# A change to a kernel

A Trainium2 kernel in Tile. Each change is traced through the code before it is run; then its result is given, and at the end why.

## The inputs

From the reference program:

~~~python
D_MODEL = 1024
BATCH = 1
SEQ = 2048
DEPTH = 2
GRID_W = 64
CTX_LEN = 256
D_CHUNK = D_MODEL // 4
D_ATTN = D_MODEL // 2
D_LRU = D_MODEL // 4
D_MIX = D_CHUNK + D_ATTN + D_LRU
CHUNK = 128
A_GROUPS = 4
A_GDIM = D_CHUNK // A_GROUPS
HEAD_DIM = 64
N_HEADS = D_ATTN // HEAD_DIM
N_KV_HEADS = N_HEADS // 4
GQA_GROUP = N_HEADS // N_KV_HEADS
D_KV = N_KV_HEADS * HEAD_DIM
Q_BLOCK = 128
ROPE_THETA = 10000.0
LRU_BLOCKS = 4
LRU_BDIM = D_LRU // LRU_BLOCKS
CONV_W = 4
LRU_C = 8.0
N_DIR = 2
IN_SPLITS = (D_CHUNK, D_CHUNK, D_CHUNK,
             D_ATTN, D_KV, D_KV, D_ATTN,
             D_LRU, D_LRU)
IN_OFFSETS = tuple(int(s) for s in np.cumsum(IN_SPLITS)[:-1])
D_IN = int(sum(IN_SPLITS))
ALPHA = (2.0 * DEPTH) ** 0.25
BETA = (8.0 * DEPTH) ** -0.25
LN_EPS = 1e-6
RMS_EPS = 1e-6
kernel_name = "hybrid_parallel_groups_dit_block"
_first_inputs = setup_inputs
_narrow_inputs = setup_inputs
~~~

The reference program's inputs, by name, type and shape:

~~~text
x: float32 [1, 2048, 1024]
c: float32 [1, 1024]
ctx: float32 [1, 256, 1024]
c_ctx: float32 [1024]
w_ada: float32 [2, 1024, 3072]
b_ada: float32 [2, 3072]
w_in: float32 [2, 1024, 2560]
a_norm_g: float32 [2, 256]
a_norm_b: float32 [2, 256]
a_ws: float32 [2, 4, 128, 128]
a_bs: float32 [2, 4, 128]
q_norm_g: float32 [2, 64]
k_norm_g: float32 [2, 64]
conv_w: float32 [2, 4, 256]
conv_b: float32 [2, 256]
lru_wr: float32 [2, 2, 4, 64, 64]
lru_br: float32 [2, 2, 256]
lru_wi: float32 [2, 2, 4, 64, 64]
lru_bi: float32 [2, 2, 256]
lru_lam: float32 [2, 2, 256]
w_o: float32 [2, 1024, 1024]
ln_g: float32 [2, 1024]
ln_b: float32 [2, 1024]
~~~

## The kernel

This version passes the check below. Parts that the changes do not touch are left out, as marked.

~~~python
import math
from contextlib import ExitStack
from types import SimpleNamespace
import concourse.bass as bass
import concourse.tile as tile
from concourse import mybir
from concourse._compat import with_exitstack
F32 = mybir.dt.float32
F16 = mybir.dt.float16
BF16 = mybir.dt.bfloat16
I32 = mybir.dt.int32
AF = mybir.ActivationFunctionType
OP = mybir.AluOpType
AX = mybir.AxisListType.X
PSUM = bass.MemoryType.PSUM
DRAM = bass.MemoryType.DRAM
D = 1024
KC = 8
SEQ = 2048
CTX = 256
TB = 256
NB = 1 + SEQ // TB
NKT = (CTX + SEQ) // 128
D_IN = 2560
ALPHA = (2.0 * 2) ** 0.25
LN_EPS = 1e-6
RMS_EPS = 1e-6
WS = 256.0
CS = 2.0 ** 6
HS = 0.5 / WS
GC = 0.044715
GT = math.sqrt(2.0 / math.pi)
def rows_bcast(src, n, parts=128):
    return bass.AP(tensor=src.tensor, offset=src.offset, ap=[[0, parts], [1, n]])
class Router:
    def __init__(self, open_pool, groups):
        self.by = {}
        for i, tags in enumerate(groups):
            pool = open_pool(i)
            for t in tags.split():
                self.by[t] = pool
    def tile(self, shape, dtype, name, tag=None, bufs=None):
        kw = {} if bufs is None else {"bufs": bufs}
        return self.by[tag or name].tile(shape, dtype, name=name, tag=tag or name, **kw)
# ... lines 45 to 50 left out
):
    nc = tc.nc
    DEPTH = w_in.shape[0]
    V, S, G, T = nc.vector, nc.scalar, nc.gpsimd, nc.tensor
    cst = ctx.enter_context(tc.tile_pool(name="cst", bufs=1))
    dr = ctx.enter_context(tc.tile_pool(name="dr", bufs=1, space=DRAM))
    idF = cst.tile([128, 128], F32, name="idF")
    idH = cst.tile([128, 128], F16, name="idH")
    nhalf = cst.tile([128, 32], F32, name="nhalf")
    vs = cst.tile([128, KC, 4], F16, name="vs")
    sel = cst.tile([4, 2], F32, name="sel")
    adaT = [[cst.tile([128, KC, 2], F32, name=f"adaT{l}{j}") for j in range(2)] for l in range(DEPTH)]
    gate_d = [dr.tile([2, D], F32, name=f"gate_d{l}") for l in range(DEPTH)]
    x1_d = dr.tile([SEQ, D], F32, name="x1_d")
    c1_d = dr.tile([CTX, D], F32, name="c1_d")
    KK = cst.tile([128, 2, NKT, 128], F16, name="KK")
    KB = cst.tile([65, 2, NKT, 128], F16, name="KB")
    VX = cst.tile([128, NKT, 2, 130], F16, name="VX")
    MZ = [cst.tile([128, 2, 65], F16, name=f"MZ{i}") for i in range(3)]
    def rsq(pool, dst, src, scale, eps, n):
        t = pool.tile([128, n], F32, name="rsq_t", tag=f"rsq{n}", bufs=2)
        G.tensor_scalar(t, src, scale, eps, op0=OP.mult, op1=OP.add)
        G.tensor_tensor(dst, t, nhalf[:, :n], op=OP.pow)
    def consts_late():
        V.memset(nhalf, -0.5)
        V.tensor_copy(idH, idF)
        V.memset(VX[:, :, :, 128:129], 1.0)
        for m in MZ:
            V.memset(m, 0.0)
        G.memset(KB[64:65], 1.0)
    def ada_start():
        with tc.tile_pool(name="c0", bufs=1) as p, tc.tile_pool(name="c0p", bufs=1, space=PSUM) as pp:
            craw = p.tile([16, 128], F32, name="craw")
# ... lines 84 to 86 left out
            for j in range(2):
                bt = p.tile([4, D], F32, name=f"bt{j}")
# ... lines 89 to 91 left out
            iot = p.tile([128, 128], I32, name="iot")
# ... lines 93 to 96 left out
            def load():
                j, k = len(ws) // KC, len(ws) % KC
                ws.append(p.tile([128, D], F32, name="wada", tag="wada", bufs=6))
                nc.sync.dma_start(ws[-1], w_ada[0, k * 128:(k + 1) * 128, j * D:(j + 1) * D])
            for _ in range(6):
                load()
            accs = [pp.tile([4, 2, 512], F32, name=f"acc{j}") for j in range(2)]
            rows = [bt.rearrange("p (a b) -> p a b", b=512) for bt in bts]
            def row(j, n):
                V.scalar_tensor_tensor(rows[j][:, n], accs[j][:, n], 1.0 / (CS * WS), rows[j][:, n],
                                       op0=OP.mult, op1=OP.add)
            def turn(j):
                tp = pp.tile([128, KC, 2], F32, name=f"tp{j}")
                for k in range(KC):
                    T.matmul(tp[:, k], rows[j][:, k // 4, k % 4 * 128:(k % 4 + 1) * 128], sel, start=True, stop=True)
                tps.append(tp)
            def split(i):
                w = ws[i].rearrange("p (a b) -> p a b", b=512)
                wh = p.tile([128, 2, 512], F16, name="wadh", tag="wadh", bufs=3)
                wl = p.tile([128, 2, 512], F16, name="wadl", tag="wadl", bufs=3)
                S.activation(wh, w, AF.Copy, scale=WS)
                V.scalar_tensor_tensor(wl, w, WS, wh, op0=OP.mult, op1=OP.subtract)
                if len(ws) < 2 * KC:
                    load()
                return wh, wl
            parts = [split(0)]
            S.activation(craw, craw, AF.Silu)
            cps = pp.tile([128, 2, KC], F32, name="cps")
            T.transpose(cps.rearrange("p i k -> p (i k)"), craw, idF[:16, :16])
            vcs = p.tile([128, KC, 2], F32, name="vcs")
# ... lines 127 to 148 left out
    GRP = {"uv": (0, 512), "ag": (512, 512), "kv": (1024, 512), "bg": (1536, 512), "cc": (2048, 512)}
    def load_w(l, g, pool, stage):
        c0, w = GRP[g]
        wh = pool.tile([128, KC, w], F16, name=f"wh_{g}")
        wl = pool.tile([128, KC, w], F16, name=f"wl_{g}")
# ... lines 154 to 163 left out
    def open_ahead(l):
        def op(i):
            return wst.enter_context(tc.tile_pool(name=f"pre{l}_{i}", bufs=1, side="right", reuse_waits="tile"))
        pre[l] = Router(op, ["wh_cc wl_cc", "xhp xlp",
                             "gqk gsw ang anb lwh lwl wsh wsl pc pch sp t0 t1 t2 t3"][:3])
    def setup(l, stile, ptile, q):
# ... lines 170 to 177 left out
        gqk = K.gqk = pool.tile([128, 2, 64], F32, "gqk")
        q.dma_start(gqk[:, 0], rows_bcast(q_norm_g[l], 64))
        q.dma_start(gqk[:, 1], rows_bcast(k_norm_g[l], 64))
        K.ang = pool.tile([128, 256], F32, "ang")
        q.dma_start(K.ang, rows_bcast(a_norm_g[l], 256))
        K.anb = pool.tile([128, 256], F32, "anb")
# ... lines 184 to 190 left out
        pc = K.pc = pool.tile([128, 26], F32, "pc")
        V.tensor_copy(pc, tps[:, 0:26])
        K.bs = pc[:, 22:26]
        K.pch = pool.tile([128, 8], F32, "pch")
# ... lines 195 to 197 left out
        gsw = K.gsw = pool.tile([128, 2, 2, 2, 16], F32, "gsw")
# ... lines 199 to 202 left out
        sp = K.sp = pool.tile([128, 4], F32, "sp")
        t0, t1, t2, t3 = (pool.tile([128, 4], F32, f"t{i}") for i in range(4))
# ... lines 205 to 207 left out
        V.tensor_scalar(t1, t0, 2.0, None, op0=OP.add)
        V.reciprocal(t1, t1)
        V.tensor_tensor(t1, t1, t0, op=OP.mult)
        V.tensor_tensor(t2, t1, t1, op=OP.mult)
# ... lines 212 to 217 left out
        V.tensor_tensor(t3, t3, t1, op=OP.mult)
        V.tensor_scalar(t3, t3, 2.0, None, op0=OP.mult)
        V.tensor_scalar(t0, pc[:, 0:4], -1.0, 0.0, op0=OP.mult, op1=OP.max)
        V.tensor_tensor(t3, t3, t0, op=OP.add)
        V.tensor_scalar(sp, t3, 8.0, None, op0=OP.mult)
# ... lines 223 to 225 left out
        wsh = K.wsh = pool.tile([128, 4, 128], F16, "wsh")
        V.tensor_copy(wsh.rearrange("p g q -> p (g q)"), wsp)
        wsl = K.wsl = pool.tile([128, 4, 128], F16, "wsl")
        V.tensor_tensor(wsl.rearrange("p g q -> p (g q)"), wsp, wsh.rearrange("p g q -> p (g q)"),
                        op=OP.subtract)
        lwh = K.lwh = pool.tile([128, 2, 2, 2, 128], F16, "lwh")
        lwl = K.lwl = pool.tile([128, 2, 2, 2, 128], F16, "lwl")
# ... lines 233 to 244 left out
    Wt = [{} for _ in range(DEPTH)]
    def pump(gens, n):
        while n and gens:
            try:
                next(gens[0])
                n -= 1
            except StopIteration:
                gens.pop(0)
    def layer(l):
        last = l == DEPTH - 1
        x_src = x[0] if l == 0 else x1_d
        c_src = ctxt[0] if l == 0 else c1_d
        x_dst = out[0] if last else x1_d
        QSd = [dr.tile([128, 8, TB], F16, name=f"QSd{l}_{b}") for b in range(NB)]
        SBd = [dr.tile([128, 2, 512], F32, name=f"SBd{l}_{b}") for b in range(NB)]
        YAd = [dr.tile([128, 2, 2, TB], F16, name=f"YAd{l}_{b}") for b in range(NB)]
        YCd = [dr.tile([128, 2, 2, TB], F16, name=f"YCd{l}_{b}") for b in range(NB)]
        LRd = [dr.tile([4, 128, 2, TB], F32, name=f"LRd{l}_{b}") for b in range(NB)]
        full = lambda b: b > 0 or not last
        ysc = lambda b: 2.0 ** -4 if b else 2.0 ** -8
        lp = lctx.enter_context(tc.tile_pool(name=f"lp{l}", bufs=1))
        hbl = [None, None]
        hbc = lp.tile([128, 2], F32, name="hbc")
        def z_phase():
            st = ExitStack()
            def op(i):
                return st.enter_context(tc.tile_pool(name=f"z{l}_{i}", bufs=1, reuse_waits="tile"))
            def pop(i):
                return st.enter_context(tc.tile_pool(name=f"zps{l}_{i}", bufs=1, space=PSUM, reuse_waits="tile"))
# ... lines 274 to 277 left out
            K = SET[l]
# ... lines 279 to 281 left out
            def stage():
                t = stg[cnt[0] % len(stg)]
                cnt[0] += 1
                return zp.tile([128, 512], F32, name="wf", tag=t, bufs=dep.get(t, 1))
            early = []
            def first_stage():
                if not early:
                    tag = "wl_kv" if cnt[0] else "wh_kv"
                    cnt[0] = 1 - cnt[0]
                    early.append(zp.tile([128, 4, 512], F32, name="wfe", tag=tag))
                    early.extend(early[0][:, i] for i in range(4))
                    early.pop(0)
                return early.pop(0)
            def ada_rest():
# ... lines 296 to 298 left out
                def ld(i):
                    l2, j, h, k = items[i]
                    ws.append(zp.tile([128, 512], F32, name="wga", tag="xm", bufs=2))
                    c0 = j * D + h * 512
                    nc.sync.dma_start(ws[-1], w_ada[l2, k * 128:(k + 1) * 128, c0:c0 + 512])
                def bias(l2, j, h):
                    row = zp.tile([4, 512], F32, name="grow", tag="grow")
                    V.memset(row, 0.0)
                    c0 = j * D + h * 512
                    nc.sync.dma_start(row[0:2], rows_bcast(b_ada[l2, c0:c0 + 512], 512, 2))
                    return row
                def fin(l2, j, h, row):
                    if j < 2:
                        tp = pp.tile([128, 4, 2], F32, name="gtr", tag="tr", bufs=2)
                        for k in range(4):
                            T.matmul(tp[:, k], row[:, k * 128:(k + 1) * 128], sel, start=True, stop=True)
                        V.tensor_scalar(adaT[l2][j][:, 4 * h:4 * h + 4], tp, float(j), None, op0=OP.add)
                    else:
                        ps = pp.tile([2, 512], F32, name="gsu", tag="tr", bufs=2)
                        T.matmul(ps, sel, row, start=True, stop=True)
                        V.tensor_copy(row[0:2], ps)
                        nc.sync.dma_start(gate_d[l2][:, h * 512:(h + 1) * 512], row[0:2])
                ld(0)
                yield
                for i in range(len(items) + 1):
# ... lines 324 to 326 left out
                    if i:
                        l2, j, h, k = items[i - 1]
                        w = parts.pop(0)
                        if k == 0:
                            acc = pp.tile([4, 512], F32, name="gtp", tag="zps", bufs=4)
# ... lines 332 to 338 left out
                    if i < len(items):
                        w = zp.tile([128, 2, 512], F16, name="wgh", tag="wgh")
# ... lines 341 to 348 left out
            W = Wt[l]
            rxb = [None] * NB
            hfl = [None, None]
            def lru(b):
                n = TB
                rx = rxb[b]
                xr = zp.tile([128, 2, n], F32, name="xr", tag="xr")
# ... lines 356 to 362 left out
                xrh = zp.tile([128, 2, n], F16, name="xrh", tag="xrh")
                V.tensor_copy(xrh, xr)
                xrl = zp.tile([128, 2, n], F16, name="xrl", tag="xrl")
# ... lines 366 to 368 left out
                rr = zp.tile([128, 2, 2, n], F32, name="gt0", tag="gt0")
                iv = []
                for d in range(2):
                    ig = zp.tile([128, 2, n], F32, name="gt1", tag="gt1", bufs=2)
                    for gi in range(2):
                        ps = pp.tile([128, 2, n], F32, name="gps", tag="zc", bufs=2)
# ... lines 375 to 391 left out
                av = zp.tile([128, 2, 2, n], F32, name="lra", tag="lra")
                S.activation(av, rr, AF.Exp, scale=-1.0)
                for d in range(2):
                    th = zp.tile([128, 2, n], F32, name="th", tag="th")
# ... lines 396 to 399 left out
                for d in range(2):
                    a, bx = av[:, d], iv[d]
                    G.tensor_tensor(bx, rr[:, d], bx, op=OP.mult)
                    if d == 0:
                        h = rr[:, 0]
                        hc = zp.tile([128, 2], F32, name="hc", tag="hc", bufs=2)
# ... lines 406 to 425 left out
            IW = 1.0 / WS
# ... lines 427 to 429 left out
            def start(g):
                if next(g, 0) is None:
                    side.append(g)
            def tick():
                pump(late, 2 if l else 4)
                for g in list(side):
                    if next(g, 0) == 0:
                        side.remove(g)
            def prep(b):
# ... lines 439 to 441 left out
                def xload(h):
                    for t in range(2):
                        xt = zp.tile([128, 512], F32, name="xn", tag="xn", bufs=4 if l == 0 else 2)
                        nc.sync.dma_start(xt, src[t * 128:(t + 1) * 128, h * 512:(h + 1) * 512])
                        xn[t, h] = xt
                xload(0)
                yield
                xh = zp.tile([128, KC, n], F16, name="xh", tag="xh", bufs=2)
                xl = zp.tile([128, KC, n], F16, name="xl", tag="xl", bufs=2)
                if l == 0:
                    yield
                for k2 in range(KC // 2):
# ... lines 454 to 456 left out
                    tr = pp.tile([128, 2, n], F32, name="tr", tag="tr", bufs=2)
                    xm = zp.tile([128, 2, n], F32, name="xm", tag="xm", bufs=2)
# ... lines 459 to 470 left out
            def nat(xT_b, t, g, c0=0):
# ... lines 472 to 474 left out
                ps = pp.tile([128, 512], F32, name="zps", tag="zps", bufs=4)
                ts = slice(t * 128, (t + 1) * 128)
                for k in range(KC):
# ... lines 478 to 480 left out
                    if t:
                        pump(fm, 1)
                    if k == 4:
                        pump(rest, 1)
                return ps
            def gmlp(b, uv, sag):
                mv = zp.tile([128, 2, 2], F32, name="mv", tag="mv")
                for t in range(2):
                    s6 = zp.tile([128, 6], F32, name="s6", tag="s6", bufs=2)
                    V.bn_stats(s6, uv[:, t, 256:512])
                    V.bn_aggr(mv[:, t], s6)
                rv = zp.tile([128, 2], F32, name="rv", tag="rv")
# ... lines 493 to 499 left out
                vhl = zp.tile([128, 2, 2, 256], F16, name="vhl", tag="vhl")
# ... lines 501 to 506 left out
                ga = pp.tile([128, 4, 2, 64], F32, name="ga", tag="zps", bufs=4)
# ... lines 508 to 518 left out
                yt = pp.tile([128, 2, n], F32, name="yt", tag="tr", bufs=2)
# ... lines 520 to 522 left out
                ya = zp.tile([128, 2, 2, n], F16, name="ya", tag="vhl")
# ... lines 524 to 526 left out
            def heads(b, qk, ss):
                h0 = 0 if full(b) else 8
                nh = 10 - h0
                rs = zp.tile([128, 2, 10], F32, name="rs", tag="rs")
                rt = zp.tile([128, 2, 10], F32, name="rt", tag="rt")
# ... lines 532 to 534 left out
                if full(b):
                    QS = zp.tile([128, 8, n], F16, name="QS", tag="QS")
                kcs, qcs = [], []
                for t in range(2):
# ... lines 539 to 541 left out
                    t1 = zp.tile([128, 10, 64], F32, name="t1", tag="t1")
# ... lines 543 to 546 left out
                    else:
                        rp = zp.tile([128, 2, 64], F32, name="rp", tag="rp")
                        r0 = (b - 1) * TB + t * 128
                        nc.sync.dma_start(rp, rope[r0:r0 + 128])
                        ct = zp.tile([128, 2, 64], F32, name="ct", tag="ct")
                        G.tensor_tensor(ct, rp[:, 0:1].to_broadcast([128, 2, 64]), K.gqk, op=OP.mult)
                        sn = zp.tile([128, 2, 64], F32, name="sn", tag="sn")
                        G.tensor_tensor(sn, rp[:, 1:2].to_broadcast([128, 2, 64]),
                                        K.gsw.rearrange("p a h s f -> p a (h s f)"), op=OP.mult)
                        t2 = zp.tile([128, 10, 64], F32, name="t2", tag="t2")
# ... lines 557 to 567 left out
                    kc = zp.tile([128, 2, 3, 64], F16, name="kc", tag="kc", bufs=2)
# ... lines 569 to 571 left out
                    if full(b):
                        qc = zp.tile([128, 8, 2, 64], F16, name="qc", tag="qc", bufs=2)
# ... lines 574 to 576 left out
                yield
                if b < NB - 1:
                    yield
                for t in range(2):
# ... lines 581 to 584 left out
                    kp = pp.tile([128, 2, 2, 128], F16, name="kp", tag="tr", bufs=2)
# ... lines 586 to 590 left out
                    if full(b):
                        qp = pp.tile([128, 8, 128], F16, name="qp", tag="tr", bufs=2)
# ... lines 593 to 595 left out
                if full(b):
                    nc.sync.dma_start(QSd[b], QS)
                if b == NB - 1:
                    fm.append(first_max(QS))
            def first_max(QS):
                keys = KK[:, 0].rearrange("p a b -> p (a b)")
                zm = zp.tile([128, 2, 5], F32, name="zm", tag="zm")
                nk = CTX + SEQ
                for i in range((nk + 511) // 512):
                    k0 = 512 * i
                    w = min(512, nk - k0)
                    for t in range(2):
                        yield
                        ps = pp.tile([128, 512], F32, name="zms", tag="tr", bufs=2)
# ... lines 610 to 612 left out
            def block(b, bi):
                xh, xl = xTb = xT.pop(b)
                if bi + 1 < NB and border[bi + 1] not in queued:
                    queue(bi + 1)
                rx = zp.tile([128, 2, n + 3], F32, name="rx", tag="rx", bufs=2)
                rxb[b] = rx
                qk = [zp.tile([128, 10, 64], F32, name=f"qk{t}", tag="qk", bufs=2) for t in range(2)]
                ss = zp.tile([128, 2, 10], F32, name="ss", tag="ss")
                sag = None
                def conv_in(cc):
                    wh, wl = W["cc"]
                    ps = pp.tile([128, n], F32, name="cps", tag="zc", bufs=2)
                    cs = slice(cc * 128, (cc + 1) * 128)
                    for k in range(KC):
                        T.matmul(ps, wh[:, k, cs], xh[:, k], start=(k == 0), stop=False)
                        T.matmul(ps, wh[:, k, cs], xl[:, k], start=False, stop=False)
                        T.matmul(ps, wl[:, k, cs], xh[:, k], start=False, stop=(k == KC - 1))
                        if k == 4:
                            pump(rest, 1)
                    return ps
                def sec_rx():
# ... lines 634 to 638 left out
                    else:
                        V.tensor_copy(rx[:, :, 0:2], rxb[b - 1][:, :, n:n + 2])
                        V.tensor_copy(rxb[b - 1][:, :, n + 2:n + 3], rx[:, :, 2:3])
                    if b == 0 or b == NB - 1:
                        V.memset(rx[:, :, n + 2:n + 3], 0.0)
                    if bi == 1:
                        pump(sets, 100)
                        start(lru(0))
                    if b >= 2 and (bi != 2 or full(0)):
                        start(lru(b - 1))
                    tick()
                def sec_rg():
                    sg = zp.tile([128, 2, n], F32, name="sg", tag="sbg")
                    for cc in range(2):
                        if cc and b == NB - 1:
                            pump(hd, 1)
                        ps = conv_in(2 + cc)
                        S.activation(sg[:, cc], ps, AF.Tanh, scale=HS)
                        V.scalar_tensor_tensor(sg[:, cc], sg[:, cc], 1.0, ps, op0=OP.add, op1=OP.mult)
                    nc.sync.dma_start(LRd[b][1], sg)
                    tick()
                def sec_ag():
                    nonlocal sag
                    sag = zp.tile([128, 2, 256], F32, name="sag", tag="sag", bufs=2)
                    for t in range(2):
                        ps = nat(xTb, t, "ag")
                        S.activation(sag[:, t], ps[:, 0:256], AF.Tanh, scale=HS)
                        V.scalar_tensor_tensor(sag[:, t], sag[:, t], 1.0, ps[:, 0:256], op0=OP.add, op1=OP.mult)
                        S.copy(qk[t][:, 0:4].rearrange("p a b -> p (a b)"), ps[:, 256:512])
                        tick()
                    if bi == 2 and not full(0):
                        start(lru(b - 1))
                def sec_kv():
                    pump(late, 100)
                    h0 = 0 if full(b) else 8
                    for t in range(2):
# ... lines 675 to 683 left out
                        sq = zp.tile([128, 10, 64], F32, name="sq", tag="t1")
# ... lines 685 to 690 left out
                def sec_uv():
                    uv = zp.tile([128, 2, 512], F32, name="uv", tag="uv")
                    for t in range(2):
                        ps = nat(xTb, t, "uv")
                        S.activation(uv[:, t], ps, AF.Square, scale=IW * math.sqrt(GC))
                        V.scalar_tensor_tensor(uv[:, t], uv[:, t], 1.0, ps, op0=OP.add, op1=OP.mult)
                        S.activation(uv[:, t], uv[:, t], AF.Tanh, scale=IW * GT)
                        V.scalar_tensor_tensor(uv[:, t], uv[:, t], 1.0, ps, op0=OP.add, op1=OP.mult)
                        tick()
                    start(gmlp(b, uv, sag))
                    if b == NB - 1:
                        start(lru(b))
                def sec_bg():
                    for t in range(2):
                        sbg = zp.tile([128, 512], F32, name="sbg", tag="th" if t and b < NB - 1 and (full(0) or bi != 2) else "sbg")
                        ps = nat(xTb, t, "bg")
                        S.activation(sbg, ps, AF.Tanh, scale=HS)
                        V.scalar_tensor_tensor(sbg, sbg, 1.0, ps, op0=OP.add, op1=OP.mult)
                        nc.sync.dma_start(SBd[b][:, t], sbg)
                        tick()
                if not full(b):
                    todo = (sec_rx, sec_kv)
                elif b < NB - 1:
                    todo = (sec_rx, sec_rg, sec_ag, sec_kv, sec_uv, sec_bg)
                else:
                    todo = (sec_rx, sec_ag, sec_kv, sec_uv, sec_rg, sec_bg)
                for sec in todo:
                    sec()
            queued = set()
            def queue(*bis):
                def chain():
                    for i in bis:
                        for _ in prep(border[i]):
                            yield
                queued.update(border[i] for i in bis)
                start(chain())
            border = list(range(NB)) if full(0) else [1, 0] + list(range(2, NB))
            with tc.manual_schedule(engines={nc.tensor.engine}):
                if border[0] in xpre:
                    xT[border[0]] = xpre.pop(border[0])
                else:
                    pump([prep(border[0])], 100)
                if l == 0:
                    pump([load_w(l, "cc", pre[l], stage)], 100)
                    sets.append(setup(l, lambda sh, dt, nm: zp.tile(sh, dt, nm, tag="xm", bufs=2),
                                      lambda sh, dt, nm: pp.tile(sh, dt, nm, tag="tr", bufs=2), nc.scalar))
# ... lines 737 to 739 left out
                if l == 0:
                    pump(late, 14)
                    start(sets[0])
                else:
                    pump(late, 8 + 2)
                for bi, b in enumerate(border):
                    if l == 0 and bi == 1:
                        rest.append(ada_rest())
                    block(b, bi)
                    while bi + 1 < NB and border[bi + 1] not in xT:
                        tick()
                while side:
                    tick()
                pump(fm, 100)
                pump(rest, 1000)
            st.close()
        def att_phase():
            st = ExitStack()
            def op(i):
                return st.enter_context(tc.tile_pool(name=f"a{l}_{i}", bufs=1, reuse_waits="tile"))
            def pop(i):
                return st.enter_context(tc.tile_pool(name=f"aps{l}_{i}", bufs=1, space=PSUM, reuse_waits="tile"))
# ... lines 762 to 764 left out
            OH = p.tile([128, KC, D], F16, name="OH")
            OL = p.tile([128, KC, D], F16, name="OL")
            gB = p.tile([128, 2, D], F32, name="gB")
            lng = p.tile([128, D], F32, name="lng")
            lnb = p.tile([128, D], F32, name="lnb")
            PE, DV, PO = range(3)
            vt = [0.0, 0.0, 0.0]
            def use(e, cost):
                vt[e] = max(vt[e], vt[PE]) + cost
            def less_busy(cv, cg, bias=0.0):
                v = max(vt[DV], vt[PE]) + cv + bias <= max(vt[PO], vt[PE]) + cg
                use(DV if v else PO, cv if v else cg)
                return V if v else G
            def lru_back(p):
                items = [(b, cc) for b in ([0] if full(0) else []) + list(range(NB - 1, 0, -1)) for cc in range(2)]
                lrs = {}
                def ld(b, cc):
                    lr = lrs[b, cc] = p.tile([128, 4, TB], F32, name="lr", tag="lr", bufs=3)
                    na = 4 if b else 3
                    nc.sync.dma_start(lr[:, 0:na], LRd[b][0:na, :, cc].rearrange("a p t -> p a t"))
                ld(*items[0])
                ld(*items[1])
                n, hbs, ycs = len(items), {}, {}
                yield
                yield
                for i in range(n + 3):
                    if 0 <= i - 3:
                        b, cc = items[i - 3]
                        hb, yc = hbs.pop((b, cc)), ycs.pop((b, cc))
                        V.scalar_tensor_tensor(yc[:, 1], hb, ysc(b) * HS, yc[:, 0], op0=OP.mult, op1=OP.subtract)
                        use(DV, 0.33)
                        nc.sync.dma_start(YCd[b][:, :, cc], yc)
                    if 0 <= i - 2 < n:
                        b, cc = items[i - 2]
                        yc = ycs[b, cc] = p.tile([128, 2, TB], F16, name="yc", tag="yc", bufs=4)
                        S.activation(yc[:, 0], hbs[b, cc], AF.Copy, scale=ysc(b) * HS)
                    if 0 <= i - 1 < n:
                        b, cc = items[i - 1]
                        lr, hb = lrs.pop((b, cc)), hbs[b, cc]
                        G.tensor_tensor(hb, lr[:, 0], hb if b else lr[:, 2], op=OP.add)
                        G.tensor_tensor(hb, hb, lr[:, 1], op=OP.mult)
                        use(PO, 1.4)
                    if i + 2 < n:
                        ld(*items[i + 2])
                    if i < n:
                        b, cc = items[i]
                        lr = lrs[b, cc]
                        hb = hbs[b, cc] = p.tile([128, TB], F32, name="hb", tag="hb", bufs=4)
                        if b:
                            V.tensor_tensor_scan(hb[:, ::-1], lr[:, 2, ::-1], lr[:, 3, ::-1], hbl[cc],
                                                 op0=OP.mult, op1=OP.add)
                            if b > 1:
                                hc = p.tile([128, 1], F32, name="hbk", tag=f"hbk{cc}", bufs=2)
                                V.tensor_copy(hc, hb[:, 0:1])
                                hbl[cc] = hc
                            use(DV, 0.4)
                    yield
            def wo_prep():
                wfs = {}
                def ld(k):
                    wfs[k] = p.tile([128, D], F32, name="wof", tag="xw", bufs=2)
                    nc.sync.dma_start(wfs[k], w_o[l, k * 128:(k + 1) * 128])
                ld(0)
                ld(1)
                for _ in range(6):
                    yield
                for k in range(KC):
                    S.activation(OH[:, k], wfs[k], AF.Copy, scale=WS)
                    yield
                    for q in range(2):
                        qs = slice(q * 512, (q + 1) * 512)
                        V.scalar_tensor_tensor(OL[:, k, qs], wfs[k][:, qs], WS, OH[:, k, qs], op0=OP.mult, op1=OP.subtract)
                        use(DV, 0.6)
                        yield
                    if k + 2 < KC:
                        ld(k + 2)
                    if k == 2:
                        nc.sync.dma_start(gB[:, 0], rows_bcast(gate_d[l][0], D))
                    if k == 3 and full(0):
                        nc.sync.dma_start(gB[:, 1], rows_bcast(gate_d[l][1], D))
                    if k == 4:
                        nc.sync.dma_start(lng, rows_bcast(ln_g[l], D))
                    if k == 5:
                        nc.sync.dma_start(lnb, rows_bcast(ln_b[l], D))
                G.tensor_scalar(gB[:, 0], gB[:, 0], 2.0 ** -4, 1.0, op0=OP.mult, op1=OP.mult)
                use(PO, 1.0)
            cuts = (0, 0, 1, 2, 4, 6, 8, 8)
            units = []
            for b in range(NB - 1, 0, -1) if last else (8, 7, 6, 1, 2, 3, 4, 5):
                for h in range(8):
                    units.append((b, h))
                    if b == 1 and full(0):
                        units += [(0, i) for i in range(cuts[h], cuts[min(h + 1, 7)])]
            blk, sbs, yas = {}, {}, {}
            def load(b):
                QS = p.tile([128, 8, TB], F16, name="aQS", tag="aQS", bufs=2)
                nc.sync.dma_start(QS, QSd[b])
                QB = p.tile([65, 8, TB], F16, name="aQB", tag="aQB", bufs=2)
                nc.sync.dma_start(QB[0:64], QSd[b][0:64])
                blk[b] = (QS, QB)
            def load_sb(b):
                sb = p.tile([128, 2, 512], F32, name="asb", tag="asb", bufs=2)
                nc.sync.dma_start(sb, SBd[b])
                sbs[b] = sb
            def load_ya(b):
                ya = p.tile([128, 2, 2, TB], F16, name="aya", tag="aya", bufs=2)
                nc.sync.dma_start(ya, YAd[b])
                yc = p.tile([128, 2, 2, TB], F16, name="ayc", tag="ayc", bufs=2)
                nc.sync.dma_start(yc, YCd[b])
                yas[b] = (ya, yc)
            def maxp(u):
                b, h = units[u]
                QS, QB = blk[b]
                kv = h // 4
                nk = CTX + SEQ if b else CTX
                mz = MZ[u % 3]
                for t in range(2 if u else 0):
                    pm = p.tile([128, 5], F32, name="pm", tag="pm", bufs=4)
                    i = 0
                    for k0 in range(0, nk, 512):
                        w = min(512, nk - k0)
                        ps = pp.tile([128, 512], F32, name="sps", tag="sps", bufs=3)
# ... lines 887 to 898 left out
                mp = pp.tile([65, TB], F32, name="mp", tag="sps", bufs=3)
# ... lines 900 to 902 left out
            def prep_ahead(l2, b, pool):
                xh = pool.tile([128, KC, TB], F16, name="xhp")
                xl = pool.tile([128, KC, TB], F16, name="xlp")
                for t in range(2):
                    ts = slice(t * 128, (t + 1) * 128)
                    xt = p.tile([128, D], F32, name="pxn", tag="pxn")
# ... lines 909 to 912 left out
                    for q in range(2):
                        tr = pp.tile([128, 4, 128], F32, name="ptr", tag="sps", bufs=3)
                        xm = p.tile([128, 4, 128], F32, name="pxm", tag="pxm")
# ... lines 916 to 924 left out
                        G.tensor_scalar(xh[:, ks, ts], xm, 1.0, 1.0, op0=OP.mult, op1=OP.mult)
                        use(PO, 0.5)
                        yield
                        V.tensor_tensor(xl[:, ks, ts], xm, xh[:, ks, ts], op=OP.subtract)
                        use(DV, 0.6)
                        yield
                xpre[b] = (xh, xl)
            def load_w_ahead(l2, g, pool):
                c0, w = GRP[g]
                wh = pool.tile([128, KC, w], F16, name=f"wh_{g}")
                wl = pool.tile([128, KC, w], F16, name=f"wl_{g}")
                Wt[l2][g] = (wh, wl)
                ws = {}
                def ld(k):
                    ws[k] = p.tile([128, 512], F32, name="wfp", tag="wad", bufs=3)
                    nc.sync.dma_start(ws[k], w_in[l2, k * 128:(k + 1) * 128, c0:c0 + w])
                ld(0)
                ld(1)
                for k in range(KC):
                    if k + 2 < KC:
                        ld(k + 2)
                    yield
                    yield
                    S.activation(wh[:, k], ws[k], AF.Copy, scale=WS)
                    yield
                    V.scalar_tensor_tensor(wl[:, k], ws[k], WS, wh[:, k], op0=OP.mult, op1=OP.subtract)
                    use(DV, 0.6)
            yBs, pvs, pls, exps = {}, {}, {}, []
            wos, lnq, outs, done = [], [], [], set()
            tail = [0]
            def scores(u, j):
                b, h = units[u]
                QS, QB = blk[b]
                kv = h // 4
                if j == 0 and h == 0:
                    load_sb(b)
                ps = pp.tile([128, 2, TB], F32, name="stp", tag="stp", bufs=2)
                for i in range(2):
                    kt = 2 * j + i
                    T.matmul(ps[:, i], KK[:, kv, kt], QS[:, h], start=True, stop=False)
                    T.matmul(ps[:, i], KB[:, kv, kt], QB[:, h], start=False, stop=True)
                use(PE, 0.44)
                P = p.tile([128, 2, TB], F32, name="P", tag="P", bufs=PB)
                S.activation(P, ps, AF.Exp)
                exps.append((u, j, P))
            def low():
                u, j, P = exps.pop(0)
                Ph = P.bitcast(BF16).rearrange("p i (t c) -> p i t c", c=2)[:, :, :, 1]
                Pl = p.tile([128, 2, TB], F16, name="Pl", tag="Pl", bufs=PB - 1)
                less_busy(0.6, 1.23, 0.5).tensor_tensor(Pl, P, Ph, op=OP.subtract)
                pls[u, j] = (Ph, Pl)
            def attend(u, j):
                b, h = units[u]
                kv = h // 4
                npr = NKT // 2 if b else 1
                if j == 0:
                    pvs[u] = pp.tile([128, 2, 130], F32, name="pv", tag="pv" if b else "sps", bufs=2 if b else 3)
                pv = pvs[u]
                Ph, Pl = pls.pop((u, j))
                for i in range(2):
                    kt = 2 * j + i
                    for t in range(2):
                        ts = slice(t * 128, (t + 1) * 128)
                        first = j == 0 and i == 0 and t == 0
                        end = j == npr - 1 and i == 1 and t == 1
                        T.matmul(pv[:, t, 0:129], Ph[:, i, ts], VX[:, kt, kv, 0:129], start=first,
                                 stop=False, skip_group_check=True)
                        T.matmul(pv[:, t, 64:129], Pl[:, i, ts], VX[:, kt, kv, 64:129], start=False,
                                 stop=end, skip_group_check=True)
                use(PE, 0.35)
                if j == npr - 1:
                    outs.append(head_out(u))
            def head_out(u):
                b, h = units[u]
                pv = pvs.pop(u)
                ol = p.tile([128, 2, 64], F32, name="ol", tag="ol", bufs=2)
# ... lines 1001 to 1003 left out
                if h == 0:
                    yBs[b] = p.tile([128, 2, 512], F32, name="yB", tag="yB", bufs=2)
                yB = yBs[b]
                rc = p.tile([128, 2], F32, name="rc", tag="rc", bufs=2)
# ... lines 1008 to 1011 left out
                    V.scalar_tensor_tensor(yB[:, t, hs], ol[:, t], rc[:, t:t + 1], sb[:, t, hs],
                                           op0=OP.mult, op1=OP.mult)
                use(DV, 0.7)
                if h == 7:
                    outs.append(mix_t(b))
            def mix_t(b):
                yB = yBs.pop(b)
                blk.pop(b)
                sbs.pop(b)
                yt = p.tile([128, 2, 4, TB], F16, name="yt", tag="yt", bufs=2)
                for _ in range(4):
                    yield
                for c2 in range(2):
                    ps = pp.tile([128, 2, TB], F32, name="ytp", tag="sps", bufs=3)
                    for i in range(2):
                        for t in range(2):
                            cc = 2 * c2 + i
                            T.transpose(ps[:, i, t * 128:(t + 1) * 128], yB[:, t, cc * 128:(cc + 1) * 128], idF)
                    use(PE, 0.44)
                    cs = slice(2 * c2, 2 * c2 + 2)
                    S.activation(yt[:, 0, cs], ps, AF.Copy, scale=ysc(b) * HS)
                    V.scalar_tensor_tensor(yt[:, 1, cs], ps, ysc(b) * HS, yt[:, 0, cs], op0=OP.mult, op1=OP.subtract)
                    use(DV, 0.6)
                    if not c2:
                        yield
                        yield
                wos.append(wo(b, yt))
            def wo(b, yt):
                load_ya(b)
                ya, yc = yas.pop(b)
                ci = 0 if b else 1
                src = x_src[(b - 1) * TB:b * TB] if b else c_src
                dst = x_dst[(b - 1) * TB:b * TB] if b else c1_d
                def ptile(shape, name):
                    if not tail[0]:
                        return pp.tile(shape, F32, name=name, tag="mm", bufs=1)
                    tail[0] += 1
                    return pp.tile(shape, F32, name=name, tag="sps", bufs=3)
                xts = []
                for t in range(2):
                    xt = p.tile([128, D], F32, name="xt", tag="xw", bufs=2)
                    nc.sync.dma_start(xt, src[t * 128:(t + 1) * 128])
                    xts.append(xt)
                for _ in range(3):
                    yield
                def chunk(hl, k, ts):
                    if k < 2:
                        return ya[:, hl, k, ts]
                    if k < 6:
                        return yt[:, hl, k - 2, ts]
                    return yc[:, hl, k - 6, ts]
                for t in range(2):
                    ts = slice(t * 128, (t + 1) * 128)
                    xt = xts[t]
                    while len(lnq) > 1:
                        yield
                    r = p.tile([128, D], F32, name="r", tag="r", bufs=2)
                    st6 = p.tile([128, 2, 6], F32, name="st6", tag="st6", bufs=2)
                    for nh in range(2):
                        ns = slice(nh * 512, (nh + 1) * 512)
                        ps = ptile([128, 512], "wops")
                        for k in (2, 3, 4, 5, 0, 1, 6, 7):
                            T.matmul(ps, chunk(0, k, ts), OH[:, k, ns], start=(k == 2), stop=False)
                            T.matmul(ps, chunk(0, k, ts), OL[:, k, ns], start=False, stop=False)
                            T.matmul(ps, chunk(1, k, ts), OH[:, k, ns], start=False, stop=(k == 7))
                            use(PE, 0.65)
                            yield
                        V.tensor_tensor(r[:, ns], ps, gB[:, ci, ns], op=OP.mult)
                        yield
                        V.scalar_tensor_tensor(r[:, ns], xt[:, ns], ALPHA, r[:, ns], op0=OP.mult, op1=OP.add)
                        use(DV, 1.2)
                        yield
                        V.bn_stats(st6[:, nh], r[:, ns])
                        use(DV, 0.6)
                        yield
                    lnq.append(affine(b, t, r, st6, dst[ts]))
            def affine(b, t, r, st6, dst):
                mv = p.tile([128, 2], F32, name="amv", tag="amv", bufs=2)
                V.bn_aggr(mv, st6)
                use(DV, 0.1)
                yield
                rv = p.tile([128, 1], F32, name="arv", tag="arv", bufs=2)
                rsq(p, rv, mv[:, 1:2], 1.0, LN_EPS, 1)
                use(PO, 0.7)
                yield
                yield
                nm = p.tile([128, 1], F32, name="anm", tag="anm", bufs=2)
                V.tensor_scalar(nm, mv[:, 0:1], rv, -1.0, op0=OP.mult, op1=OP.mult)
                use(DV, 0.13)
                yield
                for q in range(4):
                    qs = slice(q * 256, (q + 1) * 256)
                    S.activation(r[:, qs], r[:, qs], AF.Identity, bias=nm, scale=rv)
                    yield
                    e = V if tail[0] else less_busy(0.4, 0.79)
                    e.tensor_tensor(r[:, qs], r[:, qs], lng[:, qs], op=OP.mult)
                    yield
                    e = V if tail[0] else less_busy(0.4, 0.79)
                    e.tensor_tensor(r[:, qs], r[:, qs], lnb[:, qs], op=OP.add)
                    if tail[0]:
                        nc.sync.dma_start(dst[:, qs], r[:, qs])
                    yield
                if not tail[0]:
                    nc.sync.dma_start(dst, r)
                if t:
                    done.add(b)
            LAG = 4
            s0 = 136
            PB = 6
            steps = [(u, j) for u, (b, h) in enumerate(units) for j in range(NKT // 2 if b else 1)]
            mx = [maxp(u) for u in range(len(units))]
            def upto(u):
                while len(units) - len(mx) <= u and mx:
                    try:
                        next(mx[0])
                    except StopIteration:
                        mx.pop(0)
            class Rate:
                def __init__(self, rate):
                    self.rate, self.due = rate, 0.0
                def __call__(self, gens):
                    self.due += self.rate
                    n = int(self.due)
                    self.due -= n
                    pump(gens, n)
            loads = {}
            seq = [b for u, (b, h) in enumerate(units) if h == 0]
            for b, nb in zip(seq, seq[1:]):
                if b:
                    loads[(units.index((b, 0)), 3) if nb == 0 else (units.index((b, 2)), 0)] = nb
                else:
# ... lines 1143 to 1147 left out
            for u, (b, h) in enumerate(units):
                total += 14 if b else 7
                need[u] = total + 1
            pumped, due = need[0], 0.0
            def pace(s):
                nonlocal pumped, due
                u0 = steps[s][0]
                rate = 0.0
                for u in range(u0 + 1, min(u0 + 5, len(units))):
                    rate = max(rate, (need[u] - pumped) / max(begin[u] - 2 - s, 1))
                due += rate
                n = int(due)
                due -= n
                pumped += n
                return n
            rights = ExitStack()
            lrp = rights.enter_context(tc.tile_pool(name=f"lr{l}", bufs=1, side="right", reuse_waits="tile"))
            def ahead():
                while backs or 1 not in done:
                    yield
                rights.close()
                open_ahead(l + 1)
                for g in (prep_ahead(l + 1, 1, pre[l + 1]), load_w_ahead(l + 1, "cc", pre[l + 1]),
                          setup(l + 1, lambda sh, dt, nm: p.tile(sh, dt, nm, tag="wad", bufs=3),
                                lambda sh, dt, nm: pp.tile(sh, dt, nm, tag="sps", bufs=3), nc.sync)):
                    for a in g:
                        yield
            backs, preps, later = [lru_back(lrp)], [wo_prep()], [] if last else [ahead()]
            rwo, rln, rback, rprep, rlater = (Rate(x) for x in (0.8, 0.5, 0.13, 0.35, 0.8))
            with tc.manual_schedule(engines={nc.tensor.engine, nc.vector.engine, nc.scalar.engine,
                                             nc.gpsimd.engine}):
                load(units[0][0])
                pump(backs, 1)
                upto(0)
                for s in range(len(steps) + LAG):
                    if s < len(steps):
                        u, j = steps[s]
                        if j == 0:
                            upto(u)
                        if steps[s] in loads:
                            load(loads[steps[s]])
                        scores(u, j)
                        more = pace(s)
                        if more:
                            pump(mx, 1)
                    else:
                        more = 0
                    for g in list(outs):
                        pump([g], 1)
                    outs[:] = [g for g in outs if g.gi_frame is not None]
                    if len(exps) > 1 or s >= len(steps):
                        if exps:
                            low()
                    if s >= LAG:
                        attend(*steps[s - LAG])
                    if more > 1:
                        pump(mx, more - 1)
                    if not preps:
                        rwo(wos)
                        if len(wos) > 1:
                            rwo(wos)
                    rln(lnq)
                    if len(lnq) > 1:
                        rln(lnq)
                    rback(backs)
                    rprep(preps)
                    if s == s0:
                        pump(preps, 1000)
                    if s == 260:
                        pump(backs, 1000)
                    if s > s0:
                        rlater(later)
                pump(outs, 100)
                pump(later, 10000)
                tail[0] = 1
                while wos or lnq:
                    pump(wos, 1)
                    pump(lnq, 1)
            rights.close()
            st.close()
# ... lines 1228 to 1231 left out
    SET = [SimpleNamespace() for _ in range(DEPTH)]
# ... lines 1233 to 1240 left out
_INS = ['x', 'c', 'ctx', 'c_ctx', 'w_ada', 'b_ada', 'w_in', 'a_norm_g', 'a_norm_b', 'a_ws', 'a_bs',
        'q_norm_g', 'k_norm_g', 'conv_w', 'conv_b', 'lru_wr', 'lru_br', 'lru_wi', 'lru_bi', 'lru_lam',
        'w_o', 'ln_g', 'ln_b']
_OUTS = [((1, 2048, 1024), 'float32')]
def rope_table(n=SEQ, grid_w=64, theta=10000.0, nf=16):
    import numpy as np
    pos = np.arange(n)
    inv = np.power(np.float32(theta), -np.arange(nf, dtype=np.float32) / np.float32(nf)).astype(np.float32)
    tab = np.zeros((n, 2, 2, 2, nf), np.float32)
    for half, idx in enumerate((pos // grid_w, pos % grid_w)):
        ang = idx.astype(np.float32)[:, None] * inv
        co, si = np.cos(ang), np.sin(ang)
        tab[:, 0, half, 0], tab[:, 0, half, 1] = co, co
        tab[:, 1, half, 0], tab[:, 1, half, 1] = -si, si
    return tab.reshape(n, 2, 64)
def kernel(**inputs):
# ... lines 1257 to 1263 left out
    for name in _INS + ["rope"]:
        a = rope_table() if name == "rope" else _np.ascontiguousarray(inputs[name])
        arrays[f"in_{name}_dram"] = a
        args.append(nc.dram_tensor(f"in_{name}_dram", a.shape, _mybir.dt.from_np(a.dtype), kind="ExternalInput").ap())
    for i, (shape, dtype) in enumerate(_OUTS):
        dt = _mybir.dt.from_np(_np.dtype(dtype))
        args.append(nc.dram_tensor(f"out_{i}_dram", shape, dt, kind="ExternalOutput").ap())
# ... lines 1271 to 1275 left out
~~~

## The check

Each version is built for the chip and then run in the instruction-level simulator with its race detector on. The run must end, and the outputs must be finite and agree with the reference within bounds. A version can fail by a data race, a semaphore race, a deadlock, NaN or inf, wrong values, a read of memory that it has not written, or a refusal by the build. The simulator fills memory that was never written with NaN and refuses most reads of bytes that still belong to an earlier tile. Tile gives a tile its slot at its first write; tiles of one tag take their slots in the order in which the code first writes them, while other ready work may be reordered; a deadlock over slots is found when the kernel is built. The race detector takes semaphore waits and drains, with what follows from them, as order. Queue order serves between TensorE's matmuls and transposes, except in the row-tile case below; on another engine it does not order a compute instruction's write after an earlier compute instruction's read, whatever the distance. It also counts as data races, when nothing orders them, two engines on one PSUM bank and 32-partition quadrant, reads included; two matmuls from different row tiles of one tiling mode into one bank and quadrant; and two Pool instructions in which different Q7 cores both read or both write the same 16 partitions, the cores being counted from each operand's start partition. A wait on an engine's compute instruction covers its earlier compute instructions. Most reads of SBUF or PSUM bytes last written under another tensor's name are refused, padding included.

## Change 1, to the kernel above

~~~diff
--- before.py
+++ after.py
@@ -794,6 +794,8 @@
                         V.scalar_tensor_tensor(yc[:, 1], hb, ysc(b) * HS, yc[:, 0], op0=OP.mult, op1=OP.subtract)
                         use(DV, 0.33)
                         nc.sync.dma_start(YCd[b][:, :, cc], yc)
+                        if cc:
+                            stored.add(b)
                     if 0 <= i - 2 < n:
                         b, cc = items[i - 2]
                         yc = ycs[b, cc] = p.tile([128, 2, TB], F16, name="yc", tag="yc", bufs=4)
@@ -850,7 +852,7 @@
                 use(PO, 1.0)
             cuts = (0, 0, 1, 2, 4, 6, 8, 8)
             units = []
-            for b in range(NB - 1, 0, -1) if last else (8, 7, 6, 1, 2, 3, 4, 5):
+            for b in range(NB - 1, 0, -1) if last else (8, 7, 6, 5, 1, 2, 3, 4):
                 for h in range(8):
                     units.append((b, h))
                     if b == 1 and full(0):
@@ -950,7 +952,7 @@
                     V.scalar_tensor_tensor(wl[:, k], ws[k], WS, wh[:, k], op0=OP.mult, op1=OP.subtract)
                     use(DV, 0.6)
             yBs, pvs, pls, exps = {}, {}, {}, []
-            wos, lnq, outs, done = [], [], [], set()
+            wos, lnq, outs, done, stored = [], [], [], set(), set()
             tail = [0]
             def scores(u, j):
                 b, h = units[u]
@@ -1037,6 +1039,8 @@
                         yield
                 wos.append(wo(b, yt))
             def wo(b, yt):
+                while b not in stored:
+                    pump(backs, 1)
                 load_ya(b)
                 ya, yc = yas.pop(b)
                 ci = 0 if b else 1
@@ -1173,7 +1177,7 @@
                     for a in g:
                         yield
             backs, preps, later = [lru_back(lrp)], [wo_prep()], [] if last else [ahead()]
-            rwo, rln, rback, rprep, rlater = (Rate(x) for x in (0.8, 0.5, 0.13, 0.35, 0.8))
+            rwo, rln, rback, rprep, rlater = (Rate(x) for x in (0.7, 0.5, 0.13, 0.35, 0.8))
             with tc.manual_schedule(engines={nc.tensor.engine, nc.vector.engine, nc.scalar.engine,
                                              nc.gpsimd.engine}):
                 load(units[0][0])
~~~

### Trace

1. Hunks in order.
   - `lru_back` adds `stored.add(b)` after the `YCd[b][:, :, cc]` store when `cc` is 1.
   - The layer 0 order becomes 8,7,6,5,1,2,3,4; the last layer keeps 8..1.
   - `stored` is a new Python set.
   - `wo` runs `while b not in stored: pump(backs, 1)` before `load_ya`.
   - The `rwo` rate drops from 0.8 to 0.7, which touches tags yt, aya, ayc, xw, r, mm and the `done` gate of `ahead`.
   - No shape, bank or explicit semaphore changes.

2. Can the new `while` spin for ever or re-enter a running generator? `lru_back` makes 18 items in layer 0 (block 0, then 8..1, two halves each) and 16 in layer 1. The loop runs to `n + 3`, so item n-1 reaches the `i - 3` branch. Every block in `units` is therefore added; block 0 is absent from layer 1 in both places. `wo` is driven from `wos`, never from `backs`, so `next(gens[0])` is not re-entered.

3. Does the loop fire? `wo_prep` yields 30 times; at 0.35 per step it empties near s=88, so block 8's `wo` starts near 89. By then `backs` has had about 12 calls: two bare yields, then i up to 9, storing item 6. Block 8 ends at item 3 in layer 0 and item 1 in layer 1. Block 7 near s=157 needs item 5 and about 15 are stored. At s=260 `pump(backs, 1000)` would end any rest. The loop is a guard, and the YCd store is always traced before the `ayc` load, so Tile orders the DRAM pair.

4. Is `stored` bound when used? It is assigned in `att_phase` before any generator runs, and `backs` before the step loop; closures read both late.

5. Does moving block 5 disturb loads? `seq` becomes 8,7,6,5,1,0,2,3,4. Keys come from `units.index`, and the 1,0,2 neighbourhood is unchanged. The branch for b equal to 0 is left out. Block 8 still comes first, as `first_max` at `b == NB - 1` wants. `MZ[u % 3]` follows u consistently in its printed use; the body of `maxp` is partly left out.

6. The slower `rwo` raises a slot question. ACT and PE keep program order here, so `yt` (2 slots) of a third block must not be written before the first block's `wo` matmuls are issued, or ACT and PE can wait on each other. One `wo` yields 3 + 2×2×11 = 47, or 67 steps at 0.7, against 72 steps per block. Taking about two yields for `head_out` (partly left out), a block ending at step e writes yt near e+12 and appends `wo` near e+14.

7. Layer 0 by hand.
   - Block 8: 89 to 157. Block 7: 157 to 225. Block 6: 229 to 297. Block 5: 301 to 368, with its last yt read (fourth `k` of the last half) near 358.
   - Block 0's last step is about 358, so its yt write falls near 370, into block 6's slot, read out by about 287.
   - Block 1 ends at 367 and writes yt near 379, after 358: about 20 steps of slack.
   - Two entries in `wos` then double the rate: block 0 ends near 411, block 1 by about 478. Block 2 writes near 451 into block 0's slot; block 3 near 523 into block 1's.
   - Block 4 writes after the loop has ended, and block 2's `wo` ended near 535.

   The margin survives a few yields of error in `head_out`.

8. What of `lnq`? An `affine` has 16 yields, 32 steps at 0.5, doubled when two queue; two per block take 64 of 72. `while len(lnq) > 1` costs only a few yields around block 0. Tag `r` stays within two live tiles. aya and ayc, and after `wo_prep` also xw, are taken only as each `wo` starts, one after another.

9. Could `ahead` starve? It needs `backs` empty and 1 in `done`. Block 1's second affine ends near 512, before the loop ends at 588, and `pump(later, 10000)` finishes the rest. `rights.close()` still follows the emptied `backs`. `prep_ahead` reads x1_d rows of block 1, whose stores are already traced; the final burst depends only on earlier instructions. Other x1_d rows are read in layer 1, ordered by DRAM tracking.

10. No new compute operand or memory form appears, so legality and space do not move. The riskiest change is the yt reuse at block 1, closed by `if len(wos) > 1: rwo(wos)` and the 67-step count. Arithmetic per block is unchanged. The forecast is a pass, with a residual doubt over slot timing in unseen lines.

Verdict before the run: it passes the check (chance of passing: 86 in 100).

### Result

The version produced NaN or inf.

~~~text
NonfiniteError: x1_d_71 has 65536 nan elements, 100%
~~~

## Trying a fix

The message counts 65536 NaN elements, 100% of one access: 128 × 512, the size of an `xload` half. So two of `affine`'s four 256-column quarters of a 128-row tile were never stored in `x1_d`. `affine` stores each quarter under `if tail[0]`, the whole tile under `if not tail[0]`. One that finishes two quarters before `tail[0] = 1` skips their stores, then skips the whole store too; only the last two quarters reach `x1_d`. By rate 0.7, block 3's `wo` is still running when the loop ends at 588, likely leaving its t=0 `affine` in that state. The `rwo` line set it off. One store form must hold throughout an `affine`. Fixing it on entry keeps the new rate. `ptile` and the engine choices may change midway harmlessly.

~~~diff
--- before.py
+++ after.py
@@ -1091,4 +1091,5 @@
                     lnq.append(affine(b, t, r, st6, dst[ts]))
             def affine(b, t, r, st6, dst):
+                quarters = tail[0]
                 mv = p.tile([128, 2], F32, name="amv", tag="amv", bufs=2)
                 V.bn_aggr(mv, st6)
@@ -1113,8 +1114,8 @@
                     e = V if tail[0] else less_busy(0.4, 0.79)
                     e.tensor_tensor(r[:, qs], r[:, qs], lnb[:, qs], op=OP.add)
-                    if tail[0]:
+                    if quarters:
                         nc.sync.dma_start(dst[:, qs], r[:, qs])
                     yield
-                if not tail[0]:
+                if not quarters:
                     nc.sync.dma_start(dst, r)
                 if t:
~~~

Each `affine` now issues either four quarter stores or one whole store, whenever `tail[0]` changes, so all 1024 columns reach `x1_d`. The crossing `affine` keeps its `r` slot until its whole store, issued before it leaves `lnq`; at most two `r` tiles stay live. No tile or space total changes. The build already got through slot allocation. What remains is a second fault hidden behind the NaN, in layer 1 or in unseen lines. Chance of passing: 91 in 100.

The patched version passed the check.

The run confirms that one store form per `affine` removes the NaN at rate 0.7; the patched version was not run on a chip. It does not show which block was hit, nor separate the new rate from the new block order, so "By rate 0.7" and "The `rwo` line set it off" are estimates, and the step count also rests on `head_out`, which is partly left out. The message shows one unwritten half of a tile; it does not show that the other half was stored, so at least two quarters were missing, not necessarily just two. The patch cures the fault and keeps the whole change. An `affine` begun before the switch gives up early quarter stores; no other printed place needs mending.

## Why change 1 failed

When alternative stores are chosen by a flag that may change at a `yield` between the tests, the stores issued must still cover every slice; holding one choice for the whole tile ensures this. Here `tail[0]` is set outside the generator, after the step loop. The first kernel had the same flaw and was protected by timing alone: no live `affine` straddled the switch harmfully. By the code, a chip would also receive no store and layer 1 would read whatever `x1_d` held.

The trace in hindsight. Step 9 went wrong in "Other x1_d rows are read in layer 1, ordered by DRAM tracking". It assumed that every row is stored; ordering cannot help a store that is never emitted. No step followed a live `affine` across `tail[0] = 1`. Step 7 followed block 3 only to its yt write near 523 and did not carry its `wo` and `affine` to 588. Step 7 also misplaced block 0: by `cuts` its last unit follows head 5 of block 1, at step 349, not about 358, which leaves its slot conclusions standing.

Step 10 named the yt reuse at block 1 as the riskiest change, which was wrong: the risk lay in the retiming across `tail[0] = 1`.

The `stored` guard and the yt concern are not what the message reports; the patched version retains the guard, the new order and the 0.7 rate.

To carry over. When a rate or order change retimes Python generators that test a shared mode flag, follow each generator still alive at the flag's change and check that every slice is still stored, whichever mode issues the store.
